# A change to a kernel

A Trainium2 kernel in Tile for eight cores. Each change is traced through the code before it is run; then its result is given, and at the end why.

## The inputs

From the reference program:

~~~python
D_MODEL = 1024
BATCH = 1
SEQ = 512
DEPTH = 1
HEAD_DIM = 64
MIX_WIDTH = D_MODEL
N_GROUPS = 4
GROUP_WIDTH = MIX_WIDTH // N_GROUPS
HEADS_PER_GROUP = GROUP_WIDTH // HEAD_DIM
FOX_HEADS = HEADS_PER_GROUP
MOBA_HEADS = HEADS_PER_GROUP
SB_HEADS = HEADS_PER_GROUP
SWA_HEADS = HEADS_PER_GROUP
SWA_KV_HEADS = SWA_HEADS // 2
SWA_KV_WIDTH = SWA_KV_HEADS * HEAD_DIM
QUERY_BLOCK = 128
MOBA_BLOCK = 256
MOBA_TOPK = 3
MOBA_QUERY_CHUNK = 32
SWA_WINDOW = 128
NUM_BUCKETS = 32
REL_MAX_DISTANCE = 1024
RMS_EPS = 1e-6
FORGET_BIAS_INIT = 2.0
NEG_INF = -1e30
ATTN_SCALE = HEAD_DIM ** -0.5
SPLIT_SIZES = (
    GROUP_WIDTH, GROUP_WIDTH, GROUP_WIDTH, FOX_HEADS, GROUP_WIDTH,
    GROUP_WIDTH, GROUP_WIDTH, GROUP_WIDTH, GROUP_WIDTH,
    GROUP_WIDTH, GROUP_WIDTH, GROUP_WIDTH, GROUP_WIDTH,
    GROUP_WIDTH, SWA_KV_WIDTH, SWA_KV_WIDTH, GROUP_WIDTH,
)
IN_WIDTH = sum(SPLIT_SIZES)
kernel_name = 'hybrid_fox_moba_stickbreak_swa_block'
_drawn_inputs = setup_float32
def setup_float32(seed: int = 0) -> dict:
    key = jax.random.key(0)
    ks = jax.random.split(key, 10)
    x = jax.random.normal(ks[0], (BATCH, SEQ, D_MODEL), jnp.float32)
    norm_gain = 1.0 + 0.02 * jax.random.normal(ks[1], (DEPTH, D_MODEL), jnp.float32)
    w_in = jax.random.normal(ks[2], (DEPTH, D_MODEL, IN_WIDTH), jnp.float32) * D_MODEL ** -0.5
    b_forget = FORGET_BIAS_INIT + 0.1 * jax.random.normal(ks[3], (DEPTH, FOX_HEADS), jnp.float32)
    fox_qk_gain = 1.0 + 0.02 * jax.random.normal(ks[4], (DEPTH, 2, HEAD_DIM), jnp.float32)
    moba_qk_gain = 1.0 + 0.02 * jax.random.normal(ks[5], (DEPTH, 2, HEAD_DIM), jnp.float32)
    swa_qk_gain = 1.0 + 0.02 * jax.random.normal(ks[6], (DEPTH, 2, HEAD_DIM), jnp.float32)
    sinks = 0.5 * jax.random.normal(ks[7], (DEPTH, SWA_HEADS), jnp.float32)
    w_out = jax.random.normal(ks[8], (DEPTH, MIX_WIDTH, D_MODEL), jnp.float32) * MIX_WIDTH ** -0.5
    rel_bias = 0.1 * jax.random.normal(ks[9], (NUM_BUCKETS, MOBA_HEADS + SWA_HEADS), jnp.float32)
    return {'x': x, 'norm_gain': norm_gain, 'w_in': w_in, 'b_forget': b_forget,
            'fox_qk_gain': fox_qk_gain, 'moba_qk_gain': moba_qk_gain, 'swa_qk_gain': swa_qk_gain,
            'sinks': sinks, 'w_out': w_out, 'rel_bias': rel_bias}
def setup_float32(seed=0):
    import zlib
    import numpy as np
    out = dict(_drawn_inputs(seed))
    spreads = {}
    factors = {'norm_gain': 6.858,
     'b_forget': 6.71,
     'fox_qk_gain': 8.0,
     'moba_qk_gain': 8.0,
     'swa_qk_gain': 8.0,
     'sinks': 8.0,
     'rel_bias': 8.0}
    for name, (base, spread) in spreads.items():
        noise = np.random.default_rng([zlib.crc32(name.encode()), seed]).standard_normal(out[name].shape)
        drawn = base * np.exp(spread * noise) if base else spread * noise
        out[name] = __import__('jax').numpy.asarray(drawn.astype(out[name].dtype))
    for name, factor in factors.items():
        out[name] = (out[name] * factor).astype(out[name].dtype)
    return out
def setup_inputs():
    return {k: jnp.asarray(v).astype(jnp.bfloat16) for k, v in setup_float32(0).items()}
~~~

## The kernel

This version passes the check below.

~~~python
import math
import numpy as np
import ml_dtypes
from concourse import mybir, bass
from concourse.libnrt import PhysicalAddress, get_dma_mask_from_physical, logical_to_physical_core_id
from concourse.kernels.custom_comms.operand import DstId, remote_transfer
BF = mybir.dt.bfloat16
F16 = mybir.dt.float16
F32 = mybir.dt.float32
AF = mybir.ActivationFunctionType
OP = mybir.AluOpType
AX = mybir.AxisListType
NEG = -1e30
EPS = 1e-6
def input_shard_spec():
    return {}
def rel_bucket(dist):
    d = np.maximum(dist, 0)
    ratio = np.log(np.maximum(d, 1).astype(np.float32) / np.float32(16)) / np.float32(math.log(64.0))
    large = np.minimum(16 + (ratio * np.float32(16)).astype(np.int32), 31)
    return np.where(d < 16, d, large)
def masks(me, dests, per):
    taken, out = 0, {}
    for pd in sorted(dests, key=lambda d: bin(get_dma_mask_from_physical(me, d)).count("1")):
        free = get_dma_mask_from_physical(me, pd) & ~taken
        mine = [e for e in range(16) if free >> e & 1][:per]
        assert len(mine) == per
        out[pd] = sum(1 << e for e in mine)
        taken |= out[pd]
    return out
def consts():
    p = np.arange(128)[:, None]
    f = np.arange(128)[None, :]
    ident = (p == f).astype(np.float32)
    anti = (p + f == 127).astype(np.float32)
    causal = np.where(f > p, NEG, 0.0)
    strict = np.where(f >= p, NEG, 0.0)
    upper = (p <= f).astype(np.float32)
    cb = np.concatenate([ident, anti, causal, strict, upper], 1).astype(ml_dtypes.bfloat16)
    oh = np.zeros((64, 2, 640), np.float32)
    for w in range(640):
        d = 511 - w
        oh[rel_bucket(np.array(d)) if d >= 0 else 32, 0, w] = 1.0 if d >= 0 else NEG
        ok = 0 <= d < 128
        oh[rel_bucket(np.array(d)) if ok else 32, 1, w] = 1.0 if ok else NEG
    return cb, oh.astype(ml_dtypes.bfloat16)
def kernel(tc, ins, outs):
    nc = tc.nc
    PE, ACT, DVE, POOL, SP = nc.tensor, nc.scalar, nc.vector, nc.gpsimd, nc.sync
    x, W, wout, out = ins["x"], ins["w_in"], ins["w_out"], outs[0]
    GROUPS = [list(range(8))]
    cb_np, oh_np = consts()
    cb_d = nc.inline_tensor(cb_np, name="cb_const")
    oh_d = nc.inline_tensor(oh_np, name="oh_const")
    nc_all = [mybir.EngineType.PE, mybir.EngineType.Activation, mybir.EngineType.DVE, mybir.EngineType.Pool, mybir.EngineType.SP]
    with tc.sbuf_pool(name="sb", bufs=1) as sb, tc.psum_pool(name="ps", bufs=1) as pp:
        def T(shape, dt, name):
            return sb.tile(shape, dt, name=name)
        banks = [pp.tile([128, 512], F32, name=f"bank{i}") for i in range(8)]
        rot = {"list": [3, 4, 5, 6], "n": 0}
        def PS(name, dt=F32, bank=None):
            if bank is None:
                bank = rot["list"][rot["n"] % len(rot["list"])]
                rot["n"] += 1
            ap = banks[bank][:]
            return ap if dt == F32 else ap.bitcast(dt)
        def rotate(*order):
            rot["list"], rot["n"] = list(order), 0
        yw = [T([128, 256], BF, f"y{w}") for w in range(2)]
        ya = [T([128, 8, 32], BF, f"ya{w}") for w in range(2)]
        oa = [T([128, 8, 256], BF, f"oa{w}") for w in range(2)]
        ow = [T([128, 256], BF, f"o{w}") for w in range(2)]
        def arms():
            for arm in tc.SwitchCoreId([mybir.EngineType.Pool], n=128):
                rank = arm.logical % 8
                ph = [logical_to_physical_core_id(arm.logical - rank + r, arm.node_id_4, trn_type="TRN2") for r in range(8)]
                yield arm.pa.phys, rank, ph
        def send(pd, m, sem, src, dst):
            pa = PhysicalAddress.from_phys(pd)
            return remote_transfer(dst_ids=[DstId(rid=pa.rid, pnc=pa.pnc)], dma_engine_mask=m, remote_sem=sem, src=src, dst=dst)
        with tc.manual_schedule(), tc.collective(replica_groups=GROUPS, shared_outs=[t[:] for t in ya + oa], sems=4) as cc:
            cb = T([128, 5, 128], BF, "cb")
            cbv = cb_d[:, :].rearrange("p (a b) -> p a b", a=5)
            xt = T([128, 4, 1024], BF, "xt")
            for t in range(4):
                (SP if t % 2 == 0 else ACT).dma_start(out=xt[:, t, :], in_=x[0, 128 * t:128 * t + 128, :])
                if t == 0:
                    ACT.dma_start(out=cb[:, 0, :], in_=cbv[:, 0, :])
            gn = T([128, 8], BF, "gn")
            oh = T([64, 640], BF, "oh")
            relx = T([64, 128], BF, "relx")
            gt = T([128, 128], BF, "gt")
            warm = T([128, 512], BF, "warm")
            DVE.memset(warm[:], 0.0)
            wp = PS("wp")
            for _ in range(6):
                PE.matmul(wp[:], lhsT=warm[:, 0:128], rhs=warm[:], start=True, stop=True)
            POOL.dma_start(out=gn[:], in_=ins["norm_gain"][0].rearrange("(p k) -> p k", p=128))
            DVE.memset(relx[:], 0.0)
            DVE.memset(relx[32:64, :], 1.0)
            DVE.memset(gt[:], 1.0)
            ACT.preload_act_table_set("natural_log_exp_and_others")
            pall = nc.partition_id()
            ty = pall >> 2
            h = pall & 3
            ty1 = nc.s_assert_within(ty, 0, 1, skip_runtime_bounds_check_because="core index is below 8")
            meanm = T([128, 128], BF, "meanm")
            meanq = T([128, 128], BF, "meanq")
            meank = T([128, 128], BF, "meank")
            onesb = T([128, 128], BF, "onesb")
            for z in (meanm, meanq, meank):
                DVE.memset(z[:], 0.0)
            DVE.memset(meanm[0:64, 0:64], 1.0 / 64)
            DVE.memset(meanm[64:128, 64:128], 1.0 / 64)
            DVE.memset(meanq[64:128, 0:64], 1.0 / 64)
            DVE.memset(meank[64:128, 64:128], 1.0 / 64)
            DVE.memset(onesb[:], 1.0)
            ones16 = T([128, 128], F16, "ones16")
            DVE.memset(ones16[:], 1.0)
            ones32 = T([128, 128], F32, "ones32")
            DVE.memset(ones32[:], 1.0)
            epsc = T([128, 1], F32, "epsc")
            DVE.memset(epsc[:], EPS)
            POOL.dma_start(out=relx[0:32, 0:1], in_=ins["rel_bias"][:, bass.ds(pall, 1)])
            POOL.dma_start(out=oh[:], in_=oh_d[:, :, :].rearrange("k a b -> k (a b)")[:, bass.ds(ty1 * 640, 640)])
            POOL.dma_start(out=gt[0:2, 0:64], in_=ins["fox_qk_gain"][0])
            POOL.dma_start(out=gt[0:2, 64:128], in_=ins["moba_qk_gain"][0])
            POOL.dma_start(out=gt[2:4, 64:128], in_=ins["swa_qk_gain"][0])
            kz = [T([128, 512], F16, f"kz{j}") for j in range(2)]
            cpad = T([128, 4, 128], BF, "cpad")
            qs = T([128, 512], F16, "qs")
            qw = T([128, 512], F16, "qw")
            gb = T([128, 8, 64], BF, "gb")
            POOL.tensor_copy(gb[:], gn[:].unsqueeze(2).to_broadcast([128, 8, 64]))
            for z in (*kz, cpad):
                POOL.memset(z[:], 0.0)
            POOL.memset(qs[64:128, :], 0.0)
            POOL.memset(qw[0:64, :], 0.0)
            Wv = W[0].rearrange("(p k) e -> p k e", p=128)
            wr = {n: T([128, 8, 129 if n == "v" else 128], BF, "wr" + n) for n in "qkvg"}
            o1 = h * 64
            kvfix = ty * (h - (h >> 1)) * 64
            seg = {
                ("q", 0): o1 + ty * 2052, ("q", 1): o1 + ty * (3076 - 1028) + 1028,
                ("k", 0): o1 + ty * 2052 + 256, ("k", 1): o1 + ty * (3332 - 1284) + 1284 - kvfix,
                ("v", 0): o1 + ty * 2052 + 512, ("v", 1): o1 + ty * (3460 - 1540) + 1540 - kvfix,
                ("g", 0): o1 + ty * (2820 - 772) + 772, ("g", 1): o1 + ty * (3588 - 1796) + 1796,
            }
            bf_ = T([128, 1], BF, "bfcol")
            sk_ = T([128, 1], BF, "skcol")
            for n in "qkvg":
                for j in range(2):
                    off = nc.s_assert_within(seg[(n, j)], 0, 3844 - 64, skip_runtime_bounds_check_because="column offset of a head")
                    SP.dma_start(out=wr[n][:, :, 64 * j:64 * j + 64], in_=Wv[:, :, bass.ds(off, 64)])
                if n == "v":
                    SP.dma_start(out=wr["v"][:, :, 128:129], in_=Wv[:, :, bass.ds(h + 768, 1)])
                    SP.dma_start(out=bf_[:], in_=ins["b_forget"][0:1, bass.ds(h, 1)].to_broadcast([128, 1]))
                    SP.dma_start(out=sk_[:], in_=ins["sinks"][0:1, bass.ds(h, 1)].to_broadcast([128, 1]))
            SP.dma_start(out=cb[:, 1:5, :], in_=cbv[:, 1:5, :])
            ext = T([1, 640], BF, "ext")
            BT = T([128, 512], BF, "BT")
            wo = T([128, 8, 1024], BF, "wo")
            xr = [T([128, 256], BF, f"xr{w}") for w in range(2)]
            ident, anti, causal, strict, upper = (cb[:, a, :] for a in range(5))
            xT = T([128, 8, 512], BF, "xT")
            ss = T([128, 4], F32, "ss")
            junk = T([128, 1024], BF, "junk")
            id16 = T([128, 128], F16, "id16")
            DVE.tensor_copy(id16[:], ident)
            for t in range(4):
                tp = PS(f"tp{t}", BF)
                xv = xt[:, t, :].rearrange("p (d k) -> p k d", k=8)
                for k in range(8):
                    PE.transpose(tp[:, 128 * k:128 * k + 128], xv[:, k, :], ident)
                tv, sl = tp[:].rearrange("p (k t) -> p k t", k=8), slice(128 * t, 128 * t + 128)
                DVE.tensor_copy(xT[:, 0:5, sl], tv[:, 0:5, :])
                if t == 0:
                    ACT.activation(junk[:], xt[:, t, :], AF.Square, accum_out=ss[:, t:t + 1])
                ACT.copy(xT[:, 5:8, sl], tv[:, 5:8, :])
            for t in range(1, 3):
                ACT.activation(junk[:], xt[:, t, :], AF.Square, accum_out=ss[:, t:t + 1])
            junk2 = T([128, 1024], BF, "junk2")
            bt0, bt1 = PS("bt0"), PS("bt1")
            PE.matmul(bt0[:], lhsT=relx[:], rhs=oh[:, 0:512], start=True, stop=True)
            PE.matmul(bt1[:, 0:128], lhsT=relx[:], rhs=oh[:, 512:640], start=True, stop=True)
            w16 = {}
            def wfold(n):
                cols = 129 if n == "v" else 128
                w16[n] = T([128, 8, cols], F16, "w16" + n)
                for j in range(2):
                    sl = slice(64 * j, 64 * j + 64)
                    DVE.tensor_tensor(w16[n][:, :, sl], wr[n][:, :, sl], gb[:], op=OP.mult)
                if n == "v":
                    DVE.tensor_tensor(w16[n][:, :, 128:129], wr[n][:, :, 128:129], gn[:].unsqueeze(2), op=OP.mult)
            def projT(n, ks=range(8)):
                for k in ks:
                    PE.matmul(pj[n][:], lhsT=w16[n][:, k, :], rhs=xT[:, k, :], start=k == 0, stop=k == 7)
            pj = {"q": PS("pjq", bank=0)}
            qp = pj["q"]
            wfold("q")
            DVE.scalar_tensor_tensor(junk2[:], xt[:, 3, :], 1.0, xt[:, 3, :], op0=OP.mult, op1=OP.mult, accum_out=ss[:, 3:4])
            lns = T([128, 4], F32, "lns")
            rr = T([128, 4], F32, "rr")
            ACT.activation(lns[:], ss[:], AF.Ln, scale=1.0 / 1024, bias=epsc[:])
            ACT.activation(rr[:], lns[:], AF.Exp, scale=-0.5)
            projT("q")
            gc = T([128, 4], F32, "gc")
            DVE.tensor_copy(ext[:, 0:512], bt0[0:1, :])
            DVE.tensor_copy(ext[:, 512:640], bt1[0:1, 0:128])
            src = ext[0:1, 0:512]
            src = bass.AP(tensor=src.tensor, offset=src.offset, ap=[list(src.ap[0]), [1, 128], [1, 512]])
            SP.dma_start(out=BT[:], in_=src)
            for a in range(4):
                SP.dma_start(out=wo[64 * (a % 2):64 * (a % 2) + 64, 4 * (a // 2):4 * (a // 2) + 4, :],
                             in_=wout[0, 256 * a:256 * a + 256, :].rearrange("(c p) e -> p c e", p=64))
            for w in range(2):
                for q in range(4):
                    SP.dma_start(out=xr[w][32 * q:32 * q + 32, :], in_=x[0, bass.ds(pall * 32 + 256 * w, 32), 256 * q:256 * q + 256])
            sq = T([128, 512], BF, "sqq")
            ACT.activation(sq[:], qp[:], AF.Square)
            wfold("k")
            sk2 = T([128, 512], BF, "sqk")
            ep = T([128, 4], F32, "ep")
            DVE.tensor_scalar(ep[:], ss[:], EPS / 1024, EPS * EPS, op0=OP.mult, op1=OP.add)
            de = T([128, 4, 128], BF, "de")
            dh = T([128, 4, 128], F16, "dh")
            for t in range(4):
                DVE.tensor_scalar(de[:, t, :], ident, ep[:, t:t + 1], None, op0=OP.mult)
            rT = T([128, 512], F32, "rT")
            def gains():
                gtp = PS("gtp", BF, bank=6)
                PE.transpose(gtp[:, 0:128], gt[:], ident)
                DVE.tensor_copy(gc[:], gtp[:, 0:4])
                DVE.tensor_scalar(gc[:, 1:2], gc[:, 1:2], 0.125, None, op0=OP.mult)
                DVE.tensor_scalar(gc[:, 3:4], gc[:, 3:4], 0.125, None, op0=OP.mult)
            bf32 = T([128, 1], F32, "bf32")
            POOL.tensor_copy(bf32[:], bf_[:])
            up32 = T([128, 128], F32, "up32")
            POOL.tensor_copy(up32[:], upper)
            uf = T([128, 4], F32, "uf")
            gate = T([128, 512], F32, "gate")
            gg = T([128, 512], F32, "gg")
            qf = T([128, 512], F16, "qf")
            cl = T([128, 512], F32, "cl")
            def2 = de[:].rearrange("p a b -> p (a b)")
            vn = T([128, 4, 128], F16, "vn")
            ynat = T([128, 4, 128], BF, "ynat")
            def proj_g(t, gp):
                for k in range(8):
                    PE.matmul(gp[:, 128 * t:128 * t + 128], lhsT=xT[:, k, 128 * t:128 * t + 128], rhs=w16["g"][:, k, :],
                              start=k == 0, stop=k == 7)
            def gate_arg(gp):
                DVE.tensor_tensor(gg[:].rearrange("p (a b) -> p a b", a=4), gp[:, :].rearrange("p (a b) -> p a b", a=4),
                                  rr[:].unsqueeze(2).to_broadcast([128, 4, 128]), op=OP.mult)
            def proj_v(t, vp):
                o = vp[:, 256 * (t % 2):256 * (t % 2) + 129]
                for k in range(8):
                    PE.matmul(o, lhsT=xT[:, k, 128 * t:128 * t + 128], rhs=w16["v"][:, k, :], start=k == 0, stop=k == 7)
            def evac_v(t, vp, act=False):
                src = vp[:, 256 * (t % 2):256 * (t % 2) + 128]
                if act:
                    ACT.activation(vn[:, t, :], src, AF.Copy, scale=rr[:, t:t + 1])
                else:
                    DVE.tensor_scalar(vn[:, t, :], src, rr[:, t:t + 1], None, op0=OP.mult)
            class Soft:
                def __init__(self, tag, i, lo, hi, n, score, head):
                    self.tag, self.i, self.lo, self.hi, self.n, self.score, self.head = tag, i, lo, hi, n, score, head
                def s0(self):
                    self.sc = PS("sc" + self.tag)
                    self.score(self.sc, self.i)
                def s1(self):
                    self.nm = T([128, 1], F32, "nm" + self.tag)
                    DVE.tensor_reduce(self.nm[:], self.sc[:, self.lo:self.hi], axis=AX.X, op=OP.max, negate=True)
                def s2(self):
                    t = self.tag
                    self.P = T([128, self.hi - self.lo], F16, "P" + t)
                    self.rs = T([128, 1], F32, "rs" + t)
                    ACT.activation(self.P[:], self.sc[:, self.lo:self.hi], AF.Exp, bias=self.nm[:], accum_out=self.rs[:])
                def s3(self):
                    self.pt = PS("pt" + self.tag, F16)
                    for j in range(self.n // 128):
                        sl = slice(128 * j, 128 * j + 128)
                        PE.transpose(self.pt[:, sl], self.P[:, sl], id16[:])
                def s4(self):
                    self.T = T([128, self.n], F16, "ptT" + self.tag)
                    evac(self.pt, self.T, self.n)
                    DVE.reciprocal(self.rs[:], self.rs[:])
            def evac(pt, ptT, n):
                m = {512: 320, 384: 256, 256: 128, 128: 128}[n]
                DVE.tensor_copy(ptT[:, 0:m], pt[:, 0:m])
                if m < n:
                    ACT.copy(ptT[:, m:n], pt[:, m:n])
            def pv(i, head, T_, blocks):
                o = po[:, 128 * i + 64 * head:128 * i + 64 * head + 64]
                for n, b in enumerate(blocks):
                    PE.matmul(o, lhsT=T_[:, 128 * n:128 * n + 128], rhs=vn[:, b, 64 * head:64 * head + 64],
                              start=n == 0, stop=n == len(blocks) - 1)
            def yhalf(i, head, rinv=None):
                sl = slice(128 * i + 64 * head, 128 * i + 64 * head + 64)
                out_ = ynat[:, i, 64 * head:64 * head + 64]
                if rinv is None:
                    DVE.tensor_tensor(out_, po[:, sl], gate[:, sl], op=OP.mult)
                else:
                    DVE.scalar_tensor_tensor(out_, po[:, sl], rinv, gate[:, sl], op0=OP.mult, op1=OP.mult)
            def yflip(i):
                yt = po[:, 128 * i:128 * i + 64].bitcast(BF)
                PE.transpose(yt, ynat[:, i, :], ident)
                DVE.tensor_copy(yw[i // 2][:, 128 * (i % 2):128 * (i % 2) + 128], yt)
            def exchange(w):
                for me, rank, ph in arms():
                    mk_ = masks(me, ph, 2)
                    cc.remote_dma_fused([send(pd, mk_[pd], cc.sems[w].sem, yw[w][:, 32 * r:32 * r + 32], ya[w][:, rank, :])
                                         for r, pd in enumerate(ph)])
            class Pipe:
                def __init__(self, units, mults, ends, hooks={}):
                    self.u, self.mults, self.ends, self.hooks = units, mults, ends, hooks
                def step(self, n):
                    u, N = self.u, len(self.u)
                    if n < N:
                        u[n].s3()
                    if 1 <= n <= N:
                        self.mults(u[n - 1])
                    if n + 3 < N:
                        u[n + 3].s0()
                    if n + 2 < N:
                        u[n + 2].s1()
                    if n + 1 < N:
                        u[n + 1].s2()
                    if n < N:
                        u[n].s4()
                    if n in self.hooks:
                        self.hooks[n]()
                    if 1 <= n <= N:
                        self.ends(u[n - 1])
            st_a, st_b = {}, {}
            rsq = T([128, 512], F32, "rsq")
            rsk = T([128, 512], F32, "rsk")
            po = PS("po", bank=7)
            with tc.If(pall < 4) as cmp:
                rotate(3, 4, 5, 6, 7, 3, 4, 5, 6, 0, 1, 5, 3, 2, 4, 0, 6, 5, 1, 2, 0, 5)
                mq, mk = PS("mq"), PS("mk")
                vp0, vp1 = PS("vp0"), PS("vp1")
                cp = PS("cp")
                pj["k"] = kp = PS("pjk", bank=1)
                gp = PS("pjg", bank=2)
                projT("k", range(5))
                PE.matmul(mq[:], lhsT=onesb[:], rhs=def2, start=True, stop=False)
                PE.matmul(mq[:], lhsT=meanm[:], rhs=sq[:], start=False, stop=True)
                projT("k", range(5, 8))
                gains()
                ACT.activation(rsq[:], mq[:], AF.Ln)
                ACT.activation(rsq[:], rsq[:], AF.Exp, scale=-0.5)
                ACT.activation(sk2[:], kp[:], AF.Square)
                PE.matmul(mk[:], lhsT=onesb[:], rhs=def2, start=True, stop=False)
                wfold("v")
                proj_v(0, vp0)
                PE.matmul(mk[:], lhsT=meanm[:], rhs=sk2[:], start=False, stop=True)
                ACT.activation(rsk[:], mk[:], AF.Ln)
                ACT.activation(rsk[:], rsk[:], AF.Exp, scale=-0.5)
                for t in range(1, 4):
                    proj_v(t, (vp0, vp1)[t // 2])
                au = T([128, 4], F32, "au")
                lf = T([128, 4], F32, "lf")
                pre = T([128, 5], F32, "pre")
                DVE.memset(pre[:], 0.0)
                DVE.scalar_tensor_tensor(qf[:], qp[:], gc[:, 0:1], rsq[:], op0=OP.mult, op1=OP.mult)
                wfold("g")
                DVE.scalar_tensor_tensor(kz[1][64:128, :], kp[64:128, :], gc[64:128, 1:2], rsk[64:128, :], op0=OP.mult, op1=OP.mult)
                for u in range(2):
                    ff = (vp0, vp1)[u][:, :].rearrange("p (a b) -> p a b", a=2)[:, :, 128:129]
                    DVE.tensor_tensor(uf[:, 2 * u:2 * u + 2].unsqueeze(2), ff, rr[:, 2 * u:2 * u + 2].unsqueeze(2), op=OP.mult)
                DVE.tensor_scalar(uf[:], uf[:], bf32[:], None, op0=OP.add)
                ACT.activation(au[:], uf[:], AF.Abs)
                ACT.activation(au[:], au[:], AF.Exp, scale=-1.0)
                ACT.activation(au[:], au[:], AF.Ln, bias=1.0)
                for t in range(4):
                    evac_v(t, (vp0, vp1)[t // 2], True)
                proj_g(0, gp)
                def moba(sc, i):
                    S = 128 * i + 128
                    PE.matmul(sc[:, 0:S], lhsT=anti, rhs=BT[:, 384 - 128 * i:512], start=True, stop=False)
                    PE.matmul(sc[:, 0:S], lhsT=qf[:, S - 128:S], rhs=kz[1][:, 0:S], start=False, stop=True)
                crow = T([128, 512], BF, "crow")
                res = T([128, 4], F32, "res")
                def pieces():
                    neg = cp[:, 0:4].unsqueeze(2)
                    r3 = res[:].unsqueeze(2)
                    DVE.tensor_scalar(cpad[:, :, 0:1], neg, -1.0, None, op0=OP.mult)
                    DVE.scalar_tensor_tensor(r3, neg, -1.0, cpad[:, :, 0:1], op0=OP.mult, op1=OP.subtract)
                    DVE.tensor_copy(cpad[:, :, 1:2], r3)
                    DVE.tensor_tensor(cpad[:, :, 2:3], r3, cpad[:, :, 1:2], op=OP.subtract)
                def crows():
                    cr = PS("cr", BF)
                    for t in range(4):
                        PE.transpose(cr[:, 128 * t:128 * t + 128], cpad[:, t, :], ident)
                    DVE.tensor_copy(crow[:], cr[:, 0:512])
                def fox(sc, i):
                    S = 128 * i + 128
                    PE.matmul(sc[:, 0:S], lhsT=onesb[:], rhs=crow[:, 0:S], start=True, stop=False)
                    PE.matmul(sc[:, S - 128:S], lhsT=ident, rhs=causal, start=False, stop=False)
                    PE.matmul(sc[:, 0:S], lhsT=qf[:, S - 128:S], rhs=kz[0][:, 0:S], start=False, stop=True)
                def mk_unit(j, i):
                    S = 128 * i + 128
                    return Soft(f"{'fm'[j]}{i}", i, 0, S, S, moba if j else fox, j)
                units = [mk_unit(j, i) for j, i in ((1, 3), (1, 2), (0, 3), (0, 2), (1, 1), (1, 0), (0, 1), (0, 0))]
                mobas = {x.i: x for x in units if x.head}
                def mults_b(u):
                    pv(u.i, u.head, u.T, range(u.i + 1))
                def ends_b(u):
                    if u.head == 0:
                        yhalf(u.i, 1, mobas[u.i].rs[:])
                        yhalf(u.i, 0, u.rs[:])
                        yflip(u.i)
                def gate1():
                    ACT.activation(cl[:], cl[:], AF.Exp, scale=-1.0)
                    ACT.activation(cl[:], cl[:], AF.Ln, bias=1.0)
                def gate2():
                    ACT.activation(cl[:], cl[:], AF.Exp, scale=-1.0)
                    POOL.tensor_tensor(gate[:], gg[:], cl[:], op=OP.mult)
                pb = Pipe(units, mults_b, ends_b, {0: gate1, 1: gate2})
                u = units
                u[0].s0()
                DVE.scalar_tensor_tensor(lf[:], uf[:], 0.0, au[:], op0=OP.min, op1=OP.subtract)
                DVE.tensor_tensor_scan(pre[:, 1:5], lf[:], lf[:], 0.0, op0=OP.add, op1=OP.bypass)
                PE.matmul(cp[:, 0:4], lhsT=up32[:], rhs=lf[:], start=True, stop=False)
                PE.matmul(cp[:, 0:4], lhsT=ones32[:], rhs=pre[:, 0:4], start=False, stop=True)
                u[1].s0()
                u[0].s1()
                u[0].s2()
                pieces()
                DVE.scalar_tensor_tensor(kz[0][0:64, :], kp[0:64, :], gc[0:64, 1:2], rsk[0:64, :], op0=OP.mult, op1=OP.mult)
                proj_g(1, gp)
                crows()
                u[1].s1()
                proj_g(2, gp)
                proj_g(3, gp)
                u[2].s0()
                gate_arg(gp)
                DVE.tensor_scalar(cl[:], gg[:], -80.0, None, op0=OP.max)
                for n in range(5):
                    pb.step(n)
            with cmp.Else():
                rotate_b = dict(rot)
                rotate(3, 4, 5, 6, 5, 3, 7, 0, 1, 6, 5, 3, 2, 4, 0, 1, 6, 3, 5)
                vp0, vp1 = PS("vp0"), PS("vp1")
                pj["k"] = kp = PS("pjk", bank=1)
                gp = PS("pjg", bank=2)
                r64 = T([128, 4], F32, "r64")
                DVE.tensor_scalar(r64[:], rr[:], 64.0, None, op0=OP.mult)
                for t in range(4):
                    DVE.tensor_scalar(dh[:, t, :], ident, r64[:, t:t + 1], None, op0=OP.mult)
                projT("k", range(4))
                rp = PS("rp", bank=6)
                PE.matmul(rp[:], lhsT=ones16[:], rhs=dh[:].rearrange("p a b -> p (a b)"), start=True, stop=True)
                projT("k", range(4, 8))
                ACT.activation(rT[:], rp[:], AF.Copy, scale=1.0 / 64)
                DVE.scalar_tensor_tensor(qs[0:64, :], qp[0:64, :], 0.125, rT[0:64, :], op0=OP.mult, op1=OP.mult)
                wfold("v")
                ma = PS("ma")
                PE.matmul(ma[:], lhsT=onesb[:], rhs=def2, start=True, stop=False)
                PE.matmul(ma[:], lhsT=meanq[:], rhs=sq[:], start=False, stop=False)
                ACT.activation(sk2[:], kp[:], AF.Square)
                gains()
                proj_v(0, vp0)
                PE.matmul(ma[:], lhsT=meank[:], rhs=sk2[:], start=False, stop=True)
                ACT.activation(rsq[:], ma[:], AF.Ln)
                ACT.activation(rsq[:], rsq[:], AF.Exp, scale=-0.5)
                ACT.preload_act_table_set("sigmoid_and_others")
                DVE.tensor_tensor(kz[0][0:64, :], kp[0:64, :], rT[0:64, :], op=OP.mult)
                bsw = T([128, 257], BF, "bsw")
                POOL.tensor_copy(bsw[:, 0:256], BT[:, 256:512])
                POOL.tensor_copy(bsw[:, 256:257], sk_[:])
                sg = T([128, 512], F32, "sg")
                def rev(t, n):
                    a = t[:, 0:n]
                    ap = [list(q) for q in a.ap]
                    return bass.AP(tensor=a.tensor, offset=a.offset + n - 1, ap=[ap[0], [-1, n]])
                class Stick:
                    def __init__(self, i):
                        self.i, self.S = i, 128 * i + 128
                    def score(self):
                        i, S = self.i, self.S
                        self.sc = PS(f"zc{i}")
                        PE.matmul(self.sc[:, 0:S], lhsT=qs[:, S - 128:S], rhs=kz[0][:, 0:S], start=True, stop=False)
                        PE.matmul(self.sc[:, S - 128:S], lhsT=ident, rhs=strict, start=False, stop=True)
                    def sig(self):
                        self.keep = T([128, self.S], F32, f"keep{self.i}")
                        ACT.activation(self.keep[:], self.sc[:, 0:self.S], AF.Sigmoid, scale=-1.0)
                        self.C = T([128, self.S + 1], F32, f"C{self.i}")
                        POOL.memset(self.C[:, self.S:self.S + 1], 1.0)
                    def scan(self):
                        S, C = self.S, self.C
                        DVE.tensor_tensor_scan(rev(C, S), rev(self.keep, S), rev(self.keep, S), 1.0, op0=OP.mult, op1=OP.bypass)
                        self.aa = T([128, S], F16, f"aa{self.i}")
                        (POOL if self.i >= 2 else DVE).tensor_tensor(self.aa[:], C[:, 1:S + 1], C[:, 0:S], op=OP.subtract)
                    def flip(self):
                        self.pt = PS(f"apt{self.i}", F16)
                        for b in range(self.i + 1):
                            PE.transpose(self.pt[:, 128 * b:128 * b + 128], self.aa[:, 128 * b:128 * b + 128], id16[:])
                    def out(self):
                        self.T = T([128, self.S], F16, f"aptT{self.i}")
                        DVE.tensor_copy(self.T[:], self.pt[:, 0:self.S])
                def swa(sc, i):
                    lo = 128 if i == 0 else 0
                    k0 = 128 * (i - 1) + lo
                    PE.matmul(sc[:, lo:257], lhsT=anti, rhs=bsw[:, lo:257], start=True, stop=False)
                    PE.matmul(sc[:, lo:256], lhsT=qw[:, 128 * i:128 * i + 128], rhs=kz[1][:, k0:128 * i + 128], start=False, stop=True)
                s3_, s2_, s1_, s0_ = sticks = [Stick(i) for i in (3, 2, 1, 0)]
                swas = [Soft(f"w{i}", i, 128 if i == 0 else 0, 257, 128 if i == 0 else 256, swa, 1) for i in (3, 2, 1, 0)]
                def mults_a(u):
                    i, nb = u.i, u.n // 128
                    pv(i, 0, sticks[3 - i].T, range(i + 1))
                    pv(i, 1, u.T, range(i - nb + 1, i + 1))
                def ends_a(u):
                    yhalf(u.i, 0)
                    yhalf(u.i, 1, u.rs[:])
                    yflip(u.i)
                proj_v(1, vp0)
                s3_.score()
                wfold("g")
                DVE.scalar_tensor_tensor(qw[64:128, :], qp[64:128, :], gc[64:128, 2:3], rsq[0:64, :], op0=OP.mult, op1=OP.mult)
                DVE.scalar_tensor_tensor(kz[1][64:128, :], kp[64:128, :], gc[64:128, 3:4], rsq[64:128, :], op0=OP.mult, op1=OP.mult)
                s3_.sig()
                proj_v(2, vp1)
                s2_.score()
                s2_.sig()
                proj_v(3, vp1)
                evac_v(0, vp0)
                evac_v(1, vp0)
                s1_.score()
                s0_.score()
                s1_.sig()
                s0_.sig()
                s3_.scan()
                for t in range(4):
                    proj_g(t, gp)
                s2_.scan()
                w3, w2, w1, w0 = swas
                w3.s0()
                w2.s0()
                s3_.flip()
                gate_arg(gp)
                ACT.activation(sg[:], gg[:], AF.Sigmoid)
                ACT.preload_act_table_set("natural_log_exp_and_others")
                POOL.tensor_tensor(gate[:], gg[:], sg[:], op=OP.mult)
                w3.s1()
                w3.s2()
                w2.s1()
                w2.s2()
                s2_.flip()
                s1_.scan()
                s3_.out()
                evac_v(2, vp1)
                evac_v(3, vp1)
                w1.s0()
                w3.s3()
                s2_.out()
                w3.s4()
                w0.s0()
                w1.s1()
                w1.s2()
                w2.s3()
                s0_.scan()
                mults_a(w3)
                w2.s4()
                s1_.flip()
                s0_.flip()
                w0.s1()
                w0.s2()
                ends_a(w3)
                mults_a(w2)
                w1.s3()
                ends_a(w2)
            exchange(1)
            with tc.If(pall < 4) as cmp:
                rotate_a = dict(rot)
                rot.update(rotate_b)
                for n in range(5, 9):
                    pb.step(n)
            with cmp.Else():
                rot.update(rotate_a)
                s1_.out()
                w1.s4()
                w0.s3()
                s0_.out()
                w0.s4()
                mults_a(w1)
                mults_a(w0)
                ends_a(w1)
                ends_a(w0)
            exchange(0)
            for w in (1, 0):
                cc.wait_inc(cc.sems[w], 16, acquire=[ya[w][:]])
                op_ = PS(f"op{w}", bank=3 if w else 4)
                for c in range(8):
                    for q in range(4):
                        PE.matmul(op_[32 * q:32 * q + 32, 0:256], lhsT=ya[w][:, c, :], rhs=wo[:, c, 256 * q:256 * q + 256],
                                  start=c == 0, stop=c == 7)
                DVE.tensor_tensor(ow[w][:], op_[:, 0:256], xr[w][:], op=OP.add)
                for me, rank, ph in arms():
                    m = get_dma_mask_from_physical(me, ph[0])
                    m = sum(1 << e for e in [e for e in range(16) if m >> e & 1][:8])
                    cc.remote_dma_fused([send(ph[0], m, cc.sems[2 + w].sem, ow[w][:], oa[w][:, rank, :])])
                    if rank == 0:
                        cc.wait_inc(cc.sems[2 + w], 64, acquire=[oa[w][:]])
        with tc.If(pall == 0):
            for w in (1, 0):
                ov = out[0, 256 * w:256 * w + 256, :].rearrange("(r t) (q j) -> q t r j", r=8, q=4)
                for q in range(4):
                    (SP if q % 2 else ACT).dma_start(out=ov[q], in_=oa[w][32 * q:32 * q + 32])
~~~

## The check

Each version is built for the chip and then run in the instruction-level simulator with its race detector on. The run must end, and the outputs must be finite and agree with the reference within bounds. A version can fail by a data race, a semaphore race, a deadlock, NaN or inf, wrong values, a read of memory that it has not written, or a refusal by the build. The simulator fills memory that was never written with NaN and refuses most reads of bytes that still belong to an earlier tile. Tile gives a tile its slot at its first write; tiles of one tag take their slots in the order in which the code first writes them, while other ready work may be reordered; a deadlock over slots is found when the kernel is built.

## Change 1, to the kernel above

~~~diff
--- before.py
+++ after.py
@@ -173,13 +173,13 @@
                 for k in range(8):
                     PE.transpose(tp[:, 128 * k:128 * k + 128], xv[:, k, :], ident)
                 tv, sl = tp[:].rearrange("p (k t) -> p k t", k=8), slice(128 * t, 128 * t + 128)
-                DVE.tensor_copy(xT[:, 0:5, sl], tv[:, 0:5, :])
-                if t == 0:
+                if t < 3:
+                    DVE.tensor_copy(xT[:, :, sl], tv)
                     ACT.activation(junk[:], xt[:, t, :], AF.Square, accum_out=ss[:, t:t + 1])
-                ACT.copy(xT[:, 5:8, sl], tv[:, 5:8, :])
-            for t in range(1, 3):
-                ACT.activation(junk[:], xt[:, t, :], AF.Square, accum_out=ss[:, t:t + 1])
-            junk2 = T([128, 1024], BF, "junk2")
+                else:
+                    DVE.tensor_copy(xT[:, 0:5, sl], tv[:, 0:5, :])
+                    ACT.copy(xT[:, 5:8, sl], tv[:, 5:8, :])
+            ACT.activation(junk[:], xt[:, 3, :], AF.Square, accum_out=ss[:, 3:4])
             bt0, bt1 = PS("bt0"), PS("bt1")
             PE.matmul(bt0[:], lhsT=relx[:], rhs=oh[:, 0:512], start=True, stop=True)
             PE.matmul(bt1[:, 0:128], lhsT=relx[:], rhs=oh[:, 512:640], start=True, stop=True)
@@ -198,7 +198,6 @@
             pj = {"q": PS("pjq", bank=0)}
             qp = pj["q"]
             wfold("q")
-            DVE.scalar_tensor_tensor(junk2[:], xt[:, 3, :], 1.0, xt[:, 3, :], op0=OP.mult, op1=OP.mult, accum_out=ss[:, 3:4])
             lns = T([128, 4], F32, "lns")
             rr = T([128, 4], F32, "rr")
             ACT.activation(lns[:], ss[:], AF.Ln, scale=1.0 / 1024, bias=epsc[:])
@@ -224,8 +223,9 @@
             DVE.tensor_scalar(ep[:], ss[:], EPS / 1024, EPS * EPS, op0=OP.mult, op1=OP.add)
             de = T([128, 4, 128], BF, "de")
             dh = T([128, 4, 128], F16, "dh")
-            for t in range(4):
-                DVE.tensor_scalar(de[:, t, :], ident, ep[:, t:t + 1], None, op0=OP.mult)
+            def eps_diag():
+                for t in range(4):
+                    DVE.tensor_scalar(de[:, t, :], ident, ep[:, t:t + 1], None, op0=OP.mult)
             rT = T([128, 512], F32, "rT")
             def gains():
                 gtp = PS("gtp", BF, bank=6)
@@ -284,7 +284,11 @@
                 def s4(self):
                     self.T = T([128, self.n], F16, "ptT" + self.tag)
                     evac(self.pt, self.T, self.n)
+                    self.scale_gate()
+                def scale_gate(self):
+                    sl = slice(128 * self.i + 64 * self.head, 128 * self.i + 64 * self.head + 64)
                     DVE.reciprocal(self.rs[:], self.rs[:])
+                    POOL.tensor_scalar(gate[:, sl], gate[:, sl], self.rs[:], None, op0=OP.mult)
             def evac(pt, ptT, n):
                 m = {512: 320, 384: 256, 256: 128, 128: 128}[n]
                 DVE.tensor_copy(ptT[:, 0:m], pt[:, 0:m])
@@ -295,43 +299,43 @@
                 for n, b in enumerate(blocks):
                     PE.matmul(o, lhsT=T_[:, 128 * n:128 * n + 128], rhs=vn[:, b, 64 * head:64 * head + 64],
                               start=n == 0, stop=n == len(blocks) - 1)
-            def yhalf(i, head, rinv=None):
-                sl = slice(128 * i + 64 * head, 128 * i + 64 * head + 64)
-                out_ = ynat[:, i, 64 * head:64 * head + 64]
-                if rinv is None:
-                    DVE.tensor_tensor(out_, po[:, sl], gate[:, sl], op=OP.mult)
-                else:
-                    DVE.scalar_tensor_tensor(out_, po[:, sl], rinv, gate[:, sl], op0=OP.mult, op1=OP.mult)
-            def yflip(i):
-                yt = po[:, 128 * i:128 * i + 64].bitcast(BF)
-                PE.transpose(yt, ynat[:, i, :], ident)
-                DVE.tensor_copy(yw[i // 2][:, 128 * (i % 2):128 * (i % 2) + 128], yt)
+            def ytile(i):
+                DVE.tensor_tensor(ynat[:, i, :], po[:, 128 * i:128 * i + 128], gate[:, 128 * i:128 * i + 128], op=OP.mult)
+            def yflip_pe(i):
+                PE.transpose(po[:, 128 * i:128 * i + 64].bitcast(BF), ynat[:, i, :], ident)
+            def yflip_out(i):
+                DVE.tensor_copy(yw[i // 2][:, 128 * (i % 2):128 * (i % 2) + 128], po[:, 128 * i:128 * i + 64].bitcast(BF))
+            def filler(n):
+                for _ in range(n):
+                    PE.matmul(banks[6][:], lhsT=warm[:, 0:128], rhs=warm[:], start=True, stop=True)
             def exchange(w):
                 for me, rank, ph in arms():
                     mk_ = masks(me, ph, 2)
                     cc.remote_dma_fused([send(pd, mk_[pd], cc.sems[w].sem, yw[w][:, 32 * r:32 * r + 32], ya[w][:, rank, :])
                                          for r, pd in enumerate(ph)])
             class Pipe:
-                def __init__(self, units, mults, ends, hooks={}):
-                    self.u, self.mults, self.ends, self.hooks = units, mults, ends, hooks
-                def step(self, n):
+                def __init__(self, units, hooks):
+                    self.u, self.hooks = units, hooks
+                def step(self, n, parts="abc"):
                     u, N = self.u, len(self.u)
-                    if n < N:
-                        u[n].s3()
-                    if 1 <= n <= N:
-                        self.mults(u[n - 1])
-                    if n + 3 < N:
-                        u[n + 3].s0()
-                    if n + 2 < N:
-                        u[n + 2].s1()
-                    if n + 1 < N:
-                        u[n + 1].s2()
-                    if n < N:
-                        u[n].s4()
-                    if n in self.hooks:
-                        self.hooks[n]()
-                    if 1 <= n <= N:
-                        self.ends(u[n - 1])
+                    if "a" in parts:
+                        self.hooks("pe", n)
+                        if n < N:
+                            u[n].s3()
+                        if 1 <= n <= N:
+                            pv(u[n - 1].i, u[n - 1].head, u[n - 1].T, range(u[n - 1].i + 1))
+                        if n + 3 < N:
+                            u[n + 3].s0()
+                        if n + 2 < N:
+                            u[n + 2].s1()
+                        if n + 1 < N:
+                            u[n + 1].s2()
+                    if "b" in parts:
+                        self.hooks("dve", n)
+                    if "c" in parts:
+                        if n < N:
+                            u[n].s4()
+                        self.hooks("end", n)
             st_a, st_b = {}, {}
             rsq = T([128, 512], F32, "rsq")
             rsk = T([128, 512], F32, "rsk")
@@ -343,16 +347,17 @@
                 cp = PS("cp")
                 pj["k"] = kp = PS("pjk", bank=1)
                 gp = PS("pjg", bank=2)
+                eps_diag()
+                wfold("v")
                 projT("k", range(5))
                 PE.matmul(mq[:], lhsT=onesb[:], rhs=def2, start=True, stop=False)
                 PE.matmul(mq[:], lhsT=meanm[:], rhs=sq[:], start=False, stop=True)
                 projT("k", range(5, 8))
+                ACT.activation(rsq[:], mq[:], AF.Ln)
+                ACT.activation(sk2[:], kp[:], AF.Square)
+                ACT.activation(rsq[:], rsq[:], AF.Exp, scale=-0.5)
                 gains()
-                ACT.activation(rsq[:], mq[:], AF.Ln)
-                ACT.activation(rsq[:], rsq[:], AF.Exp, scale=-0.5)
-                ACT.activation(sk2[:], kp[:], AF.Square)
                 PE.matmul(mk[:], lhsT=onesb[:], rhs=def2, start=True, stop=False)
-                wfold("v")
                 proj_v(0, vp0)
                 PE.matmul(mk[:], lhsT=meanm[:], rhs=sk2[:], start=False, stop=True)
                 ACT.activation(rsk[:], mk[:], AF.Ln)
@@ -362,10 +367,13 @@
                 au = T([128, 4], F32, "au")
                 lf = T([128, 4], F32, "lf")
                 pre = T([128, 5], F32, "pre")
+                kg = T([128, 512], F32, "kg")
                 DVE.memset(pre[:], 0.0)
+                wfold("g")
                 DVE.scalar_tensor_tensor(qf[:], qp[:], gc[:, 0:1], rsq[:], op0=OP.mult, op1=OP.mult)
-                wfold("g")
                 DVE.scalar_tensor_tensor(kz[1][64:128, :], kp[64:128, :], gc[64:128, 1:2], rsk[64:128, :], op0=OP.mult, op1=OP.mult)
+                ACT.activation(kg[0:64, :], kp[0:64, :], AF.Copy, scale=gc[0:64, 1:2])
+                POOL.tensor_tensor(kz[0][0:64, :], kg[0:64, :], rsk[0:64, :], op=OP.mult)
                 for u in range(2):
                     ff = (vp0, vp1)[u][:, :].rearrange("p (a b) -> p a b", a=2)[:, :, 128:129]
                     DVE.tensor_tensor(uf[:, 2 * u:2 * u + 2].unsqueeze(2), ff, rr[:, 2 * u:2 * u + 2].unsqueeze(2), op=OP.mult)
@@ -376,6 +384,7 @@
                 for t in range(4):
                     evac_v(t, (vp0, vp1)[t // 2], True)
                 proj_g(0, gp)
+                proj_g(1, gp)
                 def moba(sc, i):
                     S = 128 * i + 128
                     PE.matmul(sc[:, 0:S], lhsT=anti, rhs=BT[:, 384 - 128 * i:512], start=True, stop=False)
@@ -403,42 +412,57 @@
                     S = 128 * i + 128
                     return Soft(f"{'fm'[j]}{i}", i, 0, S, S, moba if j else fox, j)
                 units = [mk_unit(j, i) for j, i in ((1, 3), (1, 2), (0, 3), (0, 2), (1, 1), (1, 0), (0, 1), (0, 0))]
-                mobas = {x.i: x for x in units if x.head}
-                def mults_b(u):
-                    pv(u.i, u.head, u.T, range(u.i + 1))
-                def ends_b(u):
-                    if u.head == 0:
-                        yhalf(u.i, 1, mobas[u.i].rs[:])
-                        yhalf(u.i, 0, u.rs[:])
-                        yflip(u.i)
-                def gate1():
-                    ACT.activation(cl[:], cl[:], AF.Exp, scale=-1.0)
-                    ACT.activation(cl[:], cl[:], AF.Ln, bias=1.0)
-                def gate2():
-                    ACT.activation(cl[:], cl[:], AF.Exp, scale=-1.0)
-                    POOL.tensor_tensor(gate[:], gg[:], cl[:], op=OP.mult)
-                pb = Pipe(units, mults_b, ends_b, {0: gate1, 1: gate2})
+                def hooks(where, n):
+                    if where == "end":
+                        if n == 3:
+                            ytile(3)
+                        if n == 4:
+                            ytile(2)
+                        if n == 7:
+                            ytile(1)
+                        if n == 8:
+                            ytile(0)
+                        if n == 0:
+                            ACT.activation(cl[:], cl[:], AF.Ln, bias=1.0)
+                            ACT.activation(cl[:], cl[:], AF.Exp, scale=-1.0)
+                            POOL.tensor_tensor(gate[:], gg[:], cl[:], op=OP.mult)
+                            for x in pend:
+                                x.scale_gate()
+                    if where == "pe":
+                        if n == 4:
+                            yflip_pe(3)
+                        if n == 5:
+                            yflip_pe(2)
+                        if n in (6, 7, 8):
+                            filler(1)
+                    if where == "dve":
+                        if n == 4:
+                            yflip_out(3)
+                        if n == 5:
+                            yflip_out(2)
+                pend = []
+                pb = Pipe(units, hooks)
                 u = units
                 u[0].s0()
+                proj_g(2, gp)
+                u[0].s1()
+                u[0].s2()
                 DVE.scalar_tensor_tensor(lf[:], uf[:], 0.0, au[:], op0=OP.min, op1=OP.subtract)
                 DVE.tensor_tensor_scan(pre[:, 1:5], lf[:], lf[:], 0.0, op0=OP.add, op1=OP.bypass)
+                u[1].s0()
                 PE.matmul(cp[:, 0:4], lhsT=up32[:], rhs=lf[:], start=True, stop=False)
                 PE.matmul(cp[:, 0:4], lhsT=ones32[:], rhs=pre[:, 0:4], start=False, stop=True)
-                u[1].s0()
-                u[0].s1()
-                u[0].s2()
+                proj_g(3, gp)
+                u[1].s1()
                 pieces()
-                DVE.scalar_tensor_tensor(kz[0][0:64, :], kp[0:64, :], gc[0:64, 1:2], rsk[0:64, :], op0=OP.mult, op1=OP.mult)
-                proj_g(1, gp)
                 crows()
-                u[1].s1()
-                proj_g(2, gp)
-                proj_g(3, gp)
-                u[2].s0()
                 gate_arg(gp)
                 DVE.tensor_scalar(cl[:], gg[:], -80.0, None, op0=OP.max)
+                ACT.activation(cl[:], cl[:], AF.Exp, scale=-1.0)
+                u[2].s0()
                 for n in range(5):
                     pb.step(n)
+                pb.step(5, "ab")
             with cmp.Else():
                 rotate_b = dict(rot)
                 rotate(3, 4, 5, 6, 5, 3, 7, 0, 1, 6, 5, 3, 2, 4, 0, 1, 6, 3, 5)
@@ -449,17 +473,18 @@
                 DVE.tensor_scalar(r64[:], rr[:], 64.0, None, op0=OP.mult)
                 for t in range(4):
                     DVE.tensor_scalar(dh[:, t, :], ident, r64[:, t:t + 1], None, op0=OP.mult)
+                eps_diag()
+                wfold("v")
                 projT("k", range(4))
                 rp = PS("rp", bank=6)
                 PE.matmul(rp[:], lhsT=ones16[:], rhs=dh[:].rearrange("p a b -> p (a b)"), start=True, stop=True)
                 projT("k", range(4, 8))
                 ACT.activation(rT[:], rp[:], AF.Copy, scale=1.0 / 64)
-                DVE.scalar_tensor_tensor(qs[0:64, :], qp[0:64, :], 0.125, rT[0:64, :], op0=OP.mult, op1=OP.mult)
-                wfold("v")
                 ma = PS("ma")
                 PE.matmul(ma[:], lhsT=onesb[:], rhs=def2, start=True, stop=False)
                 PE.matmul(ma[:], lhsT=meanq[:], rhs=sq[:], start=False, stop=False)
                 ACT.activation(sk2[:], kp[:], AF.Square)
+                DVE.scalar_tensor_tensor(qs[0:64, :], qp[0:64, :], 0.125, rT[0:64, :], op0=OP.mult, op1=OP.mult)
                 gains()
                 proj_v(0, vp0)
                 PE.matmul(ma[:], lhsT=meank[:], rhs=sk2[:], start=False, stop=True)
@@ -511,10 +536,6 @@
                     i, nb = u.i, u.n // 128
                     pv(i, 0, sticks[3 - i].T, range(i + 1))
                     pv(i, 1, u.T, range(i - nb + 1, i + 1))
-                def ends_a(u):
-                    yhalf(u.i, 0)
-                    yhalf(u.i, 1, u.rs[:])
-                    yflip(u.i)
                 proj_v(1, vp0)
                 s3_.score()
                 wfold("g")
@@ -567,27 +588,41 @@
                 s0_.flip()
                 w0.s1()
                 w0.s2()
-                ends_a(w3)
+                ytile(3)
                 mults_a(w2)
                 w1.s3()
-                ends_a(w2)
+                yflip_pe(3)
+                s1_.out()
+                yflip_out(3)
+                ytile(2)
+                yflip_pe(2)
+                yflip_out(2)
             exchange(1)
             with tc.If(pall < 4) as cmp:
                 rotate_a = dict(rot)
                 rot.update(rotate_b)
-                for n in range(5, 9):
+                pb.step(5, "c")
+                for n in range(6, 9):
                     pb.step(n)
+                for i in (1, 0):
+                    yflip_pe(i)
+                for i in (1, 0):
+                    yflip_out(i)
             with cmp.Else():
                 rot.update(rotate_a)
-                s1_.out()
                 w1.s4()
                 w0.s3()
                 s0_.out()
                 w0.s4()
                 mults_a(w1)
                 mults_a(w0)
-                ends_a(w1)
-                ends_a(w0)
+                filler(2)
+                ytile(1)
+                ytile(0)
+                for i in (1, 0):
+                    yflip_pe(i)
+                for i in (1, 0):
+                    yflip_out(i)
             exchange(0)
             for w in (1, 0):
                 cc.wait_inc(cc.sems[w], 16, acquire=[ya[w][:]])
~~~

### Trace

1. The hunks in order.
 - xT evacuation: DVE copies whole `tv` for t<3. `ss[:, 3:4]` moves to an ACT Square; `junk2` goes.
 - `eps_diag()` wraps the writes of `de` and is called in both branches.
 - `s4` now calls `scale_gate`: a reciprocal of `rs`, then a POOL in-place multiply of a 64-column slice of `gate`.
 - `yhalf`/`yflip` become `ytile`, `yflip_pe`, `yflip_out`; `filler` writes bank 6.
 - `Pipe` takes one `hooks` function and parts "abc".
 - If branch: new tile `kg` (F32, 2 KiB per partition); `kz[0]` goes through ACT and POOL; the gate chain moves to hook "end", n=0; `pend = []`; step 5 "ab" comes before `exchange(1)`.
 - Else branch: `wfold("v")`, the `qs` write and `s1_.out()` move; `ytile` replaces `ends_a`.
 - The tail of both branches gets `yflip_pe`, `yflip_out`, and in Else `filler(2)`.

2. xT and ss. For t=0..2, `xT[:, :, sl]` receives all eight k from DVE; t=3 is split 0:5 and 5:8. Every column is written. ss columns 0, 1, 2 come from the loop and column 3 from the ACT Square, all before `ACT.activation(lns[:], ss[:], ...)`. Nothing still names `junk2`. Closed.

3. `de`. Is it written before `def2` is read? In If, `eps_diag()` precedes the matmul into `mq`; in Else it precedes `ma`. `ep` is written earlier, in common code. Closed.

4. `kg`. `ACT.activation(kg[0:64, :], kp[0:64, :], AF.Copy, scale=gc[0:64, 1:2])` reads PSUM bank 1 on ACT, which is legal. POOL then reads `kg` and `rsk`, both in SBUF, so GPSIMD touches no PSUM. `gc` is written by `gains()`, `rsk` by the Exp. Rows 0:64 of `kg` are written before they are read, and fox reads `kz[0]` only later. Closed.

5. Bank rotation in If. The draws are mq 3, mk 4, vp0 5, vp1 6, cp 7, u0 score 3, u1 score 4, `cr` 5, u2 score 6. The reordering keeps `u[1].s0`, `crows`, `u[2].s0` in that order. Step 0 draws 0 and 1, step 1 draws 5 and 3, step 2 draws 2 and 4, step 3 draws 0 and 6, step 4 draws 5 and 1, then step 5 draws 2, step 6 draws 0, step 7 draws 5. Does the filler on bank 6 destroy a live score? Bank 6 holds u6's score, drawn at step 3. It is read by s1 at step 4 and by s2 at step 5, and the filler first runs at step 6. No value is lost.

6. The order of `po`. u0=(1,3) has pv at step 1 and u2=(0,3) at step 3, where the end hook runs `ytile(3)`. u3=(0,2) has pv at step 4, then `ytile(2)`. u6=(0,1) has pv at step 7, then `ytile(1)`; u7 has pv at step 8, then `ytile(0)`. `yflip_pe(3)` at step 4 overwrites po columns 384:448 after `ytile(3)` read them. Its clearing of has_written bits falls between finished groups, because each pv group is issued whole. Closed.

7. `yw[1]` before `exchange(1)`. `yflip_out(3)` comes in step 4 part b and `yflip_out(2)` in step 5 part b, the latter inside `pb.step(5, "ab")`. In Else both come before the exchange. u5's s4 arrives as `pb.step(5, "c")`, before step 6 runs its pv. Closed.

8. `gate` in Else. `POOL.tensor_tensor(gate[:], gg[:], sg[:], op=OP.mult)` comes before `w3.s4()`, so all four `scale_gate` calls find written data. The slices are those of head 1: 448:512 for i=3, and so on. Head 0, the stick-breaking half, needs no 1/sum, and `ytile` multiplies both halves. Each `rs` is applied once. Closed.

9. `gate` in If. Does `scale_gate` for u0 also find a written gate? Step 0 with "abc" runs part a, then part b, then part c: `u[n].s4()` first, `self.hooks("end", n)` after it. With n=0, `s4` evacuates `pt`, then calls `self.scale_gate()`. There i=3 and head=1, so sl = 448:512, and it issues `POOL.tensor_scalar(gate[:, sl], gate[:, sl], self.rs[:], ...)`. The only write of the whole gate in this branch is `POOL.tensor_tensor(gate[:], gg[:], cl[:], op=OP.mult)`, inside the "end" hook at n==0, issued after that call. Common code only creates `gate = T([128, 512], F32, "gate")` with no memset, and nothing before step 0 in the branch writes it.

10. Could `pend` defer that first scaling? `pend = []` is never appended to, and `s4` has no condition on it, so `for x in pend` does nothing. The read at step 0 thus meets 64 columns of `gate` that no instruction has written, on cores 0 to 3.

11. What follows if that read were tolerated: the full multiply replaces the slice, so u0's 1/sum is lost for the moba head, tile 3. `ytile(3)` would then use unnormalised `po`, giving finite wrong values. The NaN in the slice would be overwritten, so E could show only at the POOL op itself. Units 1 to 7 scale after the hook and are right.

12. Else tail. `s1_.out()` reads `s1_.pt`, flipped before; `mults_a(w1)` comes later. `filler(2)` on bank 6 follows `w0.s4()` and both mults, and the later `op_` tiles use banks 3 and 4. The moved `qs` write still precedes `s3_.score()`. No fault here.

13. Weighing. The unwritten read of `gate[:, 448:512]` in `u[0].s4()` is in program order ahead of the only writer, on the same engine, so no schedule cures it. It is met before the wrong values of step 11 reach the output. The forecast is a read of memory that was never written, with wrong values as the second possibility.

Verdict before the run: it reads memory that it has not written, or goes out of bounds (chance of passing: 2 in 100).

### Result

The version read memory that it had not written, or went out of bounds.

~~~text
concourse.bass_interp.WorkerFailure: Worker process crashed during simulation: 1 (exit code 1), 2 (exit code 1), 3 (exit code 1), 4 (exit code 1)
Worker 1 raised RuntimeError: Attempt to read data for sbuf tensor gate_305 (id: 63) accessed memory that's uninitialized
(The other workers' errors are in this exception's `raised`, and on stderr.)
~~~

## Trying a fix

Step 9 found this fault: the uninitialized "sbuf tensor gate_305" is `gate`, and four crashed workers match the four cores of `pall < 4`. The repair must issue the full `gate` write before `u[0].s4()`; hook "dve" at n=0 does that, and keeps `s4` common to both branches.

~~~diff
--- before.py
+++ after.py
@@ -423,4 +423,5 @@
                         if n == 8:
                             ytile(0)
+                    if where == "dve":
                         if n == 0:
                             ACT.activation(cl[:], cl[:], AF.Ln, bias=1.0)
~~~

Part b of step 0 now writes all 512 columns of `gate` before part c scales 448:512, so the read finds data and the factor of `u[0]` survives. `cl` already holds its first Exp. The empty `pend` loop stays harmless. No tile or bank draw is added. The other `scale_gate` calls precede their `ytile`. What remains is a fault in the reordered tail that the early crash hid; the recount of banks shows none. Chance of passing: 88 in 100.

The patched version passed the check.

The run confirms that the unwritten read is gone and that the reordered tail hid no fault the check sees; the patched version was not run on a chip. The patch cures the order and keeps every part of the change. It changes one order on ACT: in step 0 `ACT.copy` in `evac` now comes after the two activations. "must issue the full `gate` write before `u[0].s4()`" is too strong: by the code's order, deferring unit 0's scaling through `pend` would do as well, which was not run.

## Why change 1 failed

The rule comes from the stated check: an operand like that of this POOL multiply may not be read before something has written it, and an in-place update such as this one reads the bytes that it updates.

In the passing kernel, `s4` did not touch `gate`; the 1/sum was applied in `yhalf`, after `gate2`.

A chip would be harmed by the code's own order: the later full write erases unit 0's 1/sum. That chip result is not run.

The trace in hindsight. The forecast before the run of change 1 was right. Steps 9 and 10 decided it, and both hold: the first on the order inside step 0, the second by closing the way out through the empty `pend`. The second effect in step 11, the lost 1/sum of the moba half of tile 3, is removed in the patched version too, since the gate write now precedes the scaling.

To carry over. When a scaling is moved from the last use of a tile into an earlier pipeline stage as an in-place update, check, from the first trip on, that the stage runs after the write of the bytes that it updates, hooks included.
